# A change to a kernel

A Trainium2 kernel in Tile for eight cores. Each change is traced through the code before it is run; then its result is given, and at the end why.

## The inputs

From the reference program:

~~~python
D_MODEL = 1024
BATCH = 1
SEQ = 512
DEPTH = 2
HEAD_DIM = 64
N_HEADS = D_MODEL // HEAD_DIM
MOBA_HEADS = N_HEADS // 4
DIL_HEADS = N_HEADS - MOBA_HEADS
SB_HEAD_DIM = 128
SB_HEADS = D_MODEL // SB_HEAD_DIM
MOBA_BLOCK = 256
MOBA_TOPK = 3
DILATED_PAIRS = ((128, 1), (512, 4), (2048, 16))
Q_BLOCK = 128
SB_GROUP_BLOCKS = 8
SB_CUM = 64
FFN_DIM = ((8 * D_MODEL // 3 + 127) // 128) * 128
CONV_WIDTH = 3
ROPE_THETA = 10000.0
LN_EPS = 1e-5
N_EVEN = (DEPTH + 1) // 2
N_ODD = DEPTH // 2
DEEPNORM_ALPHA = (2 * DEPTH) ** 0.25
DEEPNORM_BETA = (8 * DEPTH) ** -0.25
kernel_name = "hybrid_moba_dilated_stickbreak_convffn"
_drawn_inputs = setup_float32
def setup_float32(seed: int = 0) -> dict:
    key = jax.random.key(0)
    ks = jax.random.split(key, 20)
    D, F = D_MODEL, FFN_DIM
    sd = D ** -0.5
    def qkv_weight(k0, n):
        a, b, c = jax.random.split(k0, 3)
        wq = jax.random.normal(a, (n, D, D), jnp.float32) * sd
        wk = jax.random.normal(b, (n, D, D), jnp.float32) * sd
        wv = jax.random.normal(c, (n, D, D), jnp.float32) * sd * DEEPNORM_BETA
        return jnp.concatenate([wq, wk, wv], axis=-1)
    return {
        "x": jax.random.normal(ks[0], (BATCH, SEQ, D), jnp.float32),
        "w_qkv_ab": qkv_weight(ks[1], N_EVEN),
        "w_o_ab": jax.random.normal(ks[2], (N_EVEN, D, D), jnp.float32) * sd * DEEPNORM_BETA,
        "w_qkv_c": qkv_weight(ks[3], N_ODD),
        "w_o_c": jax.random.normal(ks[4], (N_ODD, D, D), jnp.float32) * sd * DEEPNORM_BETA,
        "ln_mix_g": 1.0 + 0.02 * jax.random.normal(ks[5], (DEPTH, D), jnp.float32),
        "ln_mix_b": 0.02 * jax.random.normal(ks[6], (DEPTH, D), jnp.float32),
        "w_up": jax.random.normal(ks[7], (DEPTH, D, 2 * F), jnp.float32) * sd * DEEPNORM_BETA,
        "conv_w": jax.random.normal(ks[8], (DEPTH, CONV_WIDTH, 2 * F), jnp.float32) * CONV_WIDTH ** -0.5,
        "conv_b": 0.01 * jax.random.normal(ks[9], (DEPTH, 2 * F), jnp.float32),
        "w_down": jax.random.normal(ks[10], (DEPTH, F, D), jnp.float32) * F ** -0.5 * DEEPNORM_BETA,
        "ln_ffn_g": 1.0 + 0.02 * jax.random.normal(ks[11], (DEPTH, D), jnp.float32),
        "ln_ffn_b": 0.02 * jax.random.normal(ks[12], (DEPTH, D), jnp.float32),
    }
def setup_float32(seed=0):
    import zlib
    import numpy as np
    out = dict(_drawn_inputs(seed))
    spreads = {}
    factors = {'conv_b': 29.443}
    for name, (base, spread) in spreads.items():
        noise = np.random.default_rng([zlib.crc32(name.encode()), seed]).standard_normal(out[name].shape)
        drawn = base * np.exp(spread * noise) if base else spread * noise
        out[name] = __import__('jax').numpy.asarray(drawn.astype(out[name].dtype))
    for name, factor in factors.items():
        out[name] = (out[name] * factor).astype(out[name].dtype)
    return out
def setup_inputs():
    return {k: jnp.asarray(v).astype(jnp.bfloat16) for k, v in setup_float32(0).items()}
~~~

## The kernel

This version passes the check below. Lines that stand in the diff are not repeated here, as marked.

~~~python
import numpy as np
import ml_dtypes
from concourse import mybir, bass
import concourse.tile as tile
BF = mybir.dt.bfloat16
F32 = mybir.dt.float32
ACT = mybir.ActivationFunctionType
ALU = mybir.AluOpType
AX = mybir.AxisListType
G8 = [list(range(8))]
S, D, F = 512, 1024, 2816
FS = F // 8
ALPHA = float((2 * 2) ** 0.25)
EPS = 1e-5
NEG = -1.0e30
def input_shard_spec():
    return {}
def _tables():
    bf = ml_dtypes.bfloat16
    ident = np.eye(128, dtype=np.float32)
    rot = np.zeros((128, 128), np.float32)
    for h in range(2):
        for d in range(32):
            rot[h * 64 + d + 32, h * 64 + d] = -1.0
            rot[h * 64 + d, h * 64 + d + 32] = 1.0
    jj = np.arange(128)
    tri = np.where(jj[:, None] >= jj[None, :], -1.0, 0.0)
    ones = np.full((128, 128), -1.0)
    strict = np.where(jj[:, None] < jj[None, :], 0.0, NEG)
    mean = np.full((128, 128), 1.0 / D)
    cst = np.stack([ident, rot, tri, ones, strict, mean], 1).astype(bf)
    diff = 384 + np.arange(128)[:, None] - np.arange(512)[None, :]
    causal = diff >= 0
    cnt = ((diff <= 128) & causal).astype(np.int32) + (causal & (diff % 4 == 0)) + (causal & (diff % 16 == 0))
    lg = np.where(cnt > 0, np.log(np.maximum(cnt, 1).astype(np.float64)), NEG)
    hi = lg.astype(np.float32).astype(bf)
    lo = np.where(cnt > 0, lg - hi.astype(np.float64), 0.0).astype(np.float32).astype(bf)
    dil = np.stack([hi, lo], 1)
    mob = np.stack([np.where(causal, 0.0, NEG).astype(bf), np.zeros((128, 512), bf)], 1)
    masks = np.stack([mob, mob] + [dil] * 6, 0)
    inv = 1.0 / (10000.0 ** (np.arange(0, 64, 2, dtype=np.float32) / 64.0))
    ang = np.arange(S, dtype=np.float32)[None, :] * inv.astype(np.float32)[:, None]
    c = np.tile(np.cos(ang), (4, 1)).astype(np.float32)
    s = np.tile(np.sin(ang), (4, 1)).astype(np.float32)
    rope = np.stack([c, s], 1)
    return cst, masks, rope
def kernel(tc, ins, outs):
    import contextlib
    nc = tc.nc
    cst_np, mask_np, rope_np = _tables()
    cst_d = nc.inline_tensor(cst_np, name="cst_tab")
    mask_d = nc.inline_tensor(mask_np, name="mask_tab")
    rope_d = nc.inline_tensor(rope_np, name="rope_tab")
    x_in = ins["x"]
    out = outs[0]
    NOSYNC = mybir.DependencyInfo(mybir.DependencyClass.NoSync, mybir.DependencyReason.DATA)
    SYNC = mybir.DependencyInfo(mybir.DependencyClass.Sync, mybir.DependencyReason.DATA)
    with contextlib.ExitStack() as es:
        cp = es.enter_context(tc.sbuf_pool(name="const", bufs=1))
        wp = es.enter_context(tc.sbuf_pool(name="weights", bufs=1))
        ap = es.enter_context(tc.sbuf_pool(name="acts", bufs=1))
        w2p = es.enter_context(tc.sbuf_pool(name="work", bufs=2))
        w3p = es.enter_context(tc.sbuf_pool(name="work3", bufs=3))
        psu = es.enter_context(tc.psum_pool(name="psu", bufs=5))
        pso = es.enter_context(tc.psum_pool(name="pso", bufs=2))
        pss = es.enter_context(tc.psum_pool(name="pss", bufs=1))
        def psum_u(name, shape=(128, 512), dt=F32):
            return psu.tile(list(shape), dt, name=name, tag="u")
        cst = cp.tile([128, 6, 128], BF, name="cst")
        xall = ap.tile([128, 2, 8 * 512], BF, name="xall", tag="xall")
        xn = xall[:, 0, :].rearrange("p (t d) -> p t d", t=4)
        xo = ap.tile([64, D], BF, name="xo")
        mask = cp.tile([128, 2, 512], BF, name="mask")
        rope = cp.tile([128, 2, 512], F32, name="rope")
        nc.sync.dma_start(out=cst[:], in_=cst_d[:, :, :])
        for t in range(4):
            nc.sync.dma_start(out=xn[:, t, :], in_=x_in[0, t * 128:(t + 1) * 128, :])
        pid = nc.sync.partition_id()
        wqkv, wo, wup, wdn = [None] * 2, [None] * 2, [None] * 2, [None] * 2
        def dma(after=None, **kw):
            d = nc.sync.dma_start(**kw)
# ... lines 82 to 93 stand in the diff
            w = wp.tile([128, 8, D], BF, name=f"wo{l}", tag=f"wo{l}")
            for h in range(4):
# ... lines 96 to 105 stand in the diff
            w = wp.tile([128, 3, D], BF, name=f"wdn{l}")
# ... lines 107 to 114 stand in the diff
        prow = cp.tile([8, D], BF, name="prow")
        for i, n in enumerate(["ln_mix_g", "ln_mix_b", "ln_ffn_g", "ln_ffn_b"]):
            dma(out=prow[2 * i:2 * i + 2, :], in_=ins[n][:, :])
        crow = cp.tile([16, FS], BF, name="crow")
        for j in range(2):
            dma(out=crow[6 * j:6 * j + 6, :],
# ... lines 121 to 137 stand in the diff
        vpad = ap.tile([128, 4, 4, 64], BF, name="vpad")
        nc.gpsimd.memset(vpad[:], 0.0)
        qpad = ap.tile([128, 2, 512], BF, name="qpad")
        nc.gpsimd.memset(qpad[:], 0.0)
        def warmup(n, name):
# ... lines 143 to 164 stand in the diff
            for t in range(4):
                nc.tensor.transpose(pt[:, t * 128:(t + 1) * 128], xn[:, t, c * 128:(c + 1) * 128], ident)
            if c % 2 == 0:
                nc.vector.tensor_copy(xT[:, c, :], pt[:])
            else:
# ... lines 170 to 176 stand in the diff
            for c in range(8):
# ... lines 178 to 184 stand in the diff
            for c in range(3):
                n = 128 if c < 2 else 96
                nc.tensor.transpose(pp[0:n, 64 + c * 16:80 + c * 16], crow[:, c * 128:c * 128 + n], cst[0:16, 0, 0:16])
# ... lines 188 to 195 stand in the diff
                inc = cc.remote_dma_broadcast_einops(dst, src, remote_sem=r, rearrange="R p S f -> S p R f")
                cc.wait_inc(r, inc, acquire=[dst])
                return cc.last_trigger
        def allgather(dst, src, st):
            with tc.collective(replica_groups=G8, shared_outs=[dst], sems=1, stream=st) as cc:
                (r,) = cc.sems
                inc = cc.remote_dma_broadcast_einops(dst, src, remote_sem=r, repeat="R p f -> S p R f")
# ... lines 203 to 236 stand in the diff
            nc.scalar.copy(oT[:, 128:256], o_ps[:, 128:256])
            oA = w2p.tile([128, 8, 32], BF, name=f"oA{l}{h}", tag="oA")
            trig = a2a(oA[:], oT[:].rearrange("p (s f) -> p s f", s=8), STR[h])
            m_ps = pso.tile([128, 512], F32, name=f"m{l}{h}", tag="o")
            for c in range(8):
# ... lines 242 to 286 stand in the diff
                ps = psum_u(f"dn{l}{h}_{c2}")
                for ci in range(2):
                    c = 2 * c2 + ci
                    for j in range(3):
# ... lines 291 to 316 stand in the diff
        def rope_mm(j, cs):
            p2 = psum_u(f"rp{j}")
            nc.tensor.matmul(p2[:], lhsT=ident, rhs=cs[0][:], start=True, stop=False)
            nc.tensor.matmul(p2[:], lhsT=rot, rhs=cs[1][:], start=False, stop=True)
            return p2
        kT = ap.tile([128, 512], BF, name="kT")
        cs0 = proj0(0)
        cs1 = proj0(1)
        p2 = rope_mm(0, cs0)
        nc.scalar.mul(qpad[0:64, 0, :], p2[0:64, :], 0.125)
        nc.scalar.mul(qpad[64:128, 1, :], p2[64:128, :], 0.125)
        pv = psum_u("v0")
        for t in range(4):
            for k in range(8):
                nc.tensor.matmul(pv[:, t * 128:(t + 1) * 128], lhsT=xT[:, k, t * 128:(t + 1) * 128], rhs=wqkv[0][:, k, 2, :],
                                 start=(k == 0), stop=(k == 7))
        p2 = rope_mm(1, cs1)
        nc.scalar.copy(kT[:], p2[:])
        nc.vector.tensor_copy(vpad[:, :, 0:4:3, :], pv[:].rearrange("p (t h d) -> p t h d", t=4, h=2))
        nmx = cp.tile([128, 8], F32, name="nmx")
        sm = cp.tile([128, 8], F32, name="sm")
        rs = cp.tile([128, 8], F32, name="rsm")
        def attn0(hf):
            o_ps = pso.tile([128, 512], F32, name=f"oT0_{hf}", tag="o")
            qts = (0, 1) if hf == 0 else (2, 3)
            Ps, dgs = {}, {}
            for h in range(2):
                for qt in qts:
                    W = (qt + 1) * 128
                    s_ps = psum_u(f"s{h}{qt}")
                    c0 = (3 - qt) * 128
                    nc.tensor.matmul(s_ps[:, 0:W], lhsT=ident, rhs=mask[:, 0, c0:512], start=True, stop=False)
                    nc.tensor.matmul(s_ps[:, 0:W], lhsT=ident, rhs=mask[:, 1, c0:512], start=False, stop=False)
                    nc.tensor.matmul(s_ps[:, 0:W], lhsT=qpad[:, h, qt * 128:(qt + 1) * 128], rhs=kT[:, 0:W],
# ... lines 351 to 357 stand in the diff
                    nc.vector.tensor_scalar(dg[:], ident, rs[:, i:i + 1], None, op0=ALU.mult)
                    Ps[h, qt], dgs[h, qt] = P, dg
            nk = qts[1] + 1
            for h in range(2):
                for kb in range(nk):
                    pt2 = psum_u(f"pt{hf}{h}{kb}")
                    lo = max(kb, qts[0])
                    o0 = (lo - qts[0]) * 128
                    for qt in range(lo, qts[1] + 1):
                        nc.tensor.matmul(pt2[:, (qt - qts[0]) * 128:(qt - qts[0] + 1) * 128],
                                         lhsT=Ps[h, qt][:, kb * 128:(kb + 1) * 128], rhs=dgs[h, qt][:], start=True, stop=True)
                    PT = w3p.tile([128, 256], BF, name=f"PT{hf}{h}{kb}", tag="cc")
                    if kb % 2 == 0:
                        nc.scalar.copy(PT[:, o0:256], pt2[:, o0:256])
                    else:
                        nc.vector.tensor_copy(PT[:, o0:256], pt2[:, o0:256])
                    nc.tensor.matmul(o_ps[:, o0:256], lhsT=vpad[:, kb, 2 * h:2 * h + 2, :].rearrange("p a b -> p (a b)"),
                                     rhs=PT[:, o0:256], start=(h == 0 and kb == 0), stop=(h == 1 and kb == nk - 1),
                                     skip_group_check=True)
            return o_ps
# ... lines 378 to 415 stand in the diff
            nc.vector.tensor_copy(v1[:, 2 * h:2 * h + 2, :].rearrange("p a b -> p (a b)"), pv1[:, 0:256])
        def attn1(hf):
            Q0 = 256 * hf
            groups = [[1, 0]] if hf == 0 else [[3, 2], [1, 0]]
            o_ps = pso.tile([128, 512], F32, name=f"oT1_{hf}", tag="o")
            zs, spans = [], {}
            for gi, g in enumerate(groups):
                z = psum_u(f"z{hf}{gi}")
                off = 0
                for n_, kb in enumerate(g):
                    q0 = max(Q0, kb * 128)
                    wd = Q0 + 256 - q0
                    spans[kb] = (gi, off, q0, wd)
                    diag = kb * 128 >= Q0
                    if diag:
                        nc.tensor.matmul(z[:, off:off + 128], lhsT=ident, rhs=strict, start=(n_ == 0), stop=False,
                                         skip_group_check=True)
                    nc.tensor.matmul(z[:, off:off + wd], lhsT=kT1[:, kb * 128:kb * 128 + 128], rhs=qT1[:, q0:q0 + wd],
                                     start=(n_ == 0 and not diag), stop=True, skip_group_check=True)
                    off += wd
                zs.append((z, off))
            sps = []
            first = True
            for gi, g in enumerate(groups):
                z, Wt = zs[gi]
                mn = w2p.tile([128, 512], F32, name=f"mn{hf}{gi}", tag="mn")
                nc.vector.tensor_scalar(mn[:, 0:Wt], z[:, 0:Wt], 40.0, None, op0=ALU.min)
                act(mn[:, 0:Wt], mn[:, 0:Wt], ACT.Exp)
                act(mn[:, 0:Wt], mn[:, 0:Wt], ACT.Ln, bias=one_t[:])
                spt = w2p.tile([128, 512], BF, name=f"sp{hf}{gi}", tag="spt")
                nc.vector.tensor_tensor(spt[:, 0:Wt], mn[:, 0:Wt], z[:, 0:Wt], op=ALU.max)
                sps.append(spt)
                for kb in g:
                    _, off, q0, wd = spans[kb]
                    for k2 in range(kb + 1, (2 if hf == 0 else 4)):
                        gi2, off2, q2, wd2 = spans[k2]
                        nc.tensor.matmul(z[:, off + q2 - q0:off + wd], lhsT=mones, rhs=sps[gi2][:, off2:off2 + wd2],
                                         start=False, stop=False, skip_group_check=True)
                    nc.tensor.matmul(z[:, off:off + wd], lhsT=tri, rhs=spt[:, off:off + wd], start=False, stop=True,
                                     skip_group_check=True)
                a = w2p.tile([128, 512], BF, name=f"a{hf}{gi}", tag="a")
                act(a[:, 0:Wt], z[:, 0:Wt], ACT.Exp)
                for kb in g:
                    _, off, q0, wd = spans[kb]
                    nc.tensor.matmul(o_ps[:, q0 - Q0:256], lhsT=v1[:, kb, :], rhs=a[:, off:off + wd],
                                     start=first, stop=(kb == 0), skip_group_check=True)
                    first = False
            return o_ps
        qkv1(0, ga)
# ... lines 465 to 474 stand in the diff
                nc.tensor.transpose(po[0:32, c * 128:(c + 1) * 128], x4b[:, c, :], ident)
            on = w2p.tile([32, D], BF, name=f"on{h}", tag="on")
            nc.vector.tensor_copy(on[:, 0:512], po[0:32, 0:512])
            nc.scalar.copy(on[:, 512:1024], po[0:32, 512:1024])
# ... lines 479 to 485 stand in the diff
~~~

## The check

Each version is built for the chip and then run in the instruction-level simulator with its race detector on. The run must end, and the outputs must be finite and agree with the reference within bounds. A version can fail by a data race, a semaphore race, a deadlock, NaN or inf, wrong values, a read of memory that it has not written, or a refusal by the build. The simulator fills memory that was never written with NaN and refuses most reads of bytes that still belong to an earlier tile. Tile gives a tile its slot at its first write; tiles of one tag take their slots in the order in which the code first writes them, while other ready work may be reordered; a deadlock over slots is found when the kernel is built. The race detector takes semaphore waits and drains, with what follows from them, as order. Queue order serves between TensorE's matmuls and transposes, except in the row-tile case below; on another engine it does not order a compute instruction's write after an earlier compute instruction's read, whatever the distance. It also counts as data races, when nothing orders them, two engines on one PSUM bank and 32-partition quadrant, reads included; two matmuls from different row tiles of one tiling mode into one bank and quadrant; and two Pool instructions in which different Q7 cores both read or both write the same 16 partitions, the cores being counted from each operand's start partition. A wait on an engine's compute instruction covers its earlier compute instructions. Most reads of SBUF or PSUM bytes last written under another tensor's name are refused, padding included.

## Change 1, to the kernel above

~~~diff
--- before.py
+++ after.py
@@ -82,12 +82,14 @@
             if after is not None:
                 tc.add_manual_dep(d.ins, after.ins.name, SYNC, reason="load gate")
             return d
-        def load_wqkv(l, after=None):
+        def load_wqkv(l, after=None, rope_first=None):
             src = ins["w_qkv_ab"] if l == 0 else ins["w_qkv_c"]
             w = wp.tile([128, 8, 3, 128], BF, name=f"wqkv{l}")
             for j in range(3):
                 dma(after, out=w[:, :, j, :],
                     in_=src[0, :, bass.ds(pid * 128 + j * D, 128)].rearrange("(c p) n -> p c n", p=128))
+                if j == 0 and rope_first is not None:
+                    rope_first()
             wqkv[l] = w
         def load_wo(l, after=None):
             src = ins["w_o_ab"] if l == 0 else ins["w_o_c"]
@@ -96,10 +98,10 @@
                 dma(after, out=w[:, 2 * h:2 * h + 2, :],
                     in_=src[0, 256 * h:256 * h + 256, :].rearrange("(c p) n -> p c n", p=128))
             wo[l] = w
-        def load_wup(l, after=None):
+        def load_wup(l, after=(None, None)):
             w = wp.tile([128, 8, 2, FS], BF, name=f"wup{l}")
             for j in range(2):
-                dma(after, out=w[:, :, j, :],
+                dma(after[j], out=w[:, :, j, :],
                     in_=ins["w_up"][l, :, bass.ds(pid * FS + j * F, FS)].rearrange("(c p) n -> p c n", p=128))
             wup[l] = w
         def load_wdn(l, after=None):
@@ -107,8 +109,7 @@
             dma(after, out=w[:, 0:2, :], in_=ins["w_down"][l, bass.ds(pid * FS, 256), :].rearrange("(j p) d -> p j d", p=128))
             dma(after, out=w[0:96, 2, :], in_=ins["w_down"][l, bass.ds(pid * FS + 256, 96), :])
             wdn[l] = w
-        load_wqkv(0)
-        dma(out=rope[:], in_=rope_d[:, :, :])
+        load_wqkv(0, rope_first=lambda: dma(out=rope[:], in_=rope_d[:, :, :]))
         dma(out=mask[:], in_=mask_d[bass.ds(pid, 1), :, :, :].rearrange("o p a b -> (o p) a b"))
         for h in range(2):
             dma(out=xo[32 * h:32 * h + 32, :], in_=x_in[0, bass.ds(pid * 32 + 256 * h, 32), :])
@@ -121,17 +122,13 @@
                 in_=ins["conv_w"][:, :, bass.ds(pid * FS + j * F, FS)].rearrange("l j f -> (l j) f"))
             dma(out=crow[12 + 2 * j:14 + 2 * j, :], in_=ins["conv_b"][:, bass.ds(pid * FS + j * F, FS)])
         load_wo(0)
-        load_wup(0)
-        load_wdn(0)
         ident = cst[:, 0, :]
         rot = cst[:, 1, :]
         tri = cst[:, 2, :]
         mones = cst[:, 3, :]
         strict = cst[:, 4, :]
         mean_w = cst[:, 5, :]
-        eps_t = cp.tile([128, 1], F32, name="eps_t")
         one_t = cp.tile([128, 1], F32, name="one_t")
-        nc.vector.memset(eps_t[:], EPS)
         nc.vector.memset(one_t[:], 1.0)
         warm = cp.tile([128, 512], BF, name="warm")
         nc.vector.memset(warm[:], 0.0)
@@ -143,22 +140,12 @@
             ps = psum_u(f"warm_{name}")
             for _ in range(n):
                 nc.tensor.matmul(ps[:], lhsT=warm[:, 0:128], rhs=warm[:], start=True, stop=True)
-        tab = {"pre": None, "name": None, "used": []}
-        def table(name):
-            if tab["name"] == name:
-                return
-            pre = nc.scalar.preload_act_table_set(name)
-            for u in tab["used"]:
-                tc.add_manual_dep(pre.ins, u.name, NOSYNC, reason="act table")
-            tab.update(pre=pre, name=name, used=[])
+        pre = nc.scalar.preload_act_table_set("natural_log_exp_and_others")
         def act(o, i, func, **kw):
-            table("silu_and_others" if func == ACT.Silu else "natural_log_exp_and_others")
             a_ = nc.scalar.activation(o, i, func, **kw)
-            tc.add_manual_dep(a_.ins, tab["pre"].ins.name, NOSYNC, reason="act table")
-            tab["used"].append(a_.ins)
+            tc.add_manual_dep(a_.ins, pre.ins.name, NOSYNC, reason="act table")
             return a_
-        table("natural_log_exp_and_others")
-        warmup(8, "w0")
+        warmup(6, "w0")
         xT = xall[:, 1, :].rearrange("p (c t) -> p c t", c=8)
         for c in range(8):
             pt = psum_u(f"xt{c}", dt=BF)
@@ -170,7 +157,13 @@
                 nc.scalar.copy(xT[:, c, :], pt[:])
         par = cp.tile([128, 8, 8], F32, name="par")
         cpm = cp.tile([128, 3, 16], F32, name="cpm")
+        parb = cp.tile([128, 8, 8], BF, name="parb")
         gb = cp.tile([128, 8, 8, 32], BF, name="gb")
+        ncb = cp.tile([128, 3, 4], F32, name="ncb")
+        ub = [[ap.tile([128, 514], BF, name=f"ub{c}{j}") for j in range(2)] for c in range(3)]
+        for c in range(3):
+            for j in range(2):
+                nc.gpsimd.memset(ub[c][j][:, 0:2], 0.0)
         res0 = [ap.tile([128, 8, 32], F32, name=f"res0{h}") for h in range(2)]
         def setup_params():
             pt = psum_u("xo_t", dt=BF)
@@ -178,7 +171,7 @@
                 nc.tensor.transpose(pt[:, c * 64:(c + 1) * 64], xo[:, c * 128:(c + 1) * 128], cst[0:64, 0, 0:64])
             pv_ = pt[:].rearrange("p (c h t) -> p c h t", c=8, h=2)
             for h in range(2):
-                nc.vector.tensor_copy(res0[h][:], pv_[:, :, h, :])
+                nc.scalar.mul(res0[h][:], pv_[:, :, h, :], ALPHA)
             pp = psum_u("pp_t", dt=BF)
             for c in range(8):
                 nc.tensor.transpose(pp[:, c * 8:(c + 1) * 8], prow[:, c * 128:(c + 1) * 128], cst[0:8, 0, 0:8])
@@ -188,8 +181,33 @@
             nc.vector.tensor_copy(par[:].rearrange("p a b -> p (a b)"), pp[:, 0:64])
             nc.vector.tensor_copy(cpm[:, 0:2, :].rearrange("p a b -> p (a b)"), pp[:, 64:96])
             nc.vector.tensor_copy(cpm[0:96, 2, :], pp[0:96, 96:112])
+            nc.vector.tensor_copy(parb[:], par[:])
+            nc.vector.tensor_scalar(ncb[:, 0:2, :], cpm[:, 0:2, 12:16], -1.0, None, op0=ALU.mult)
+            nc.vector.tensor_scalar(ncb[0:96, 2, :], cpm[0:96, 2, 12:16], -1.0, None, op0=ALU.mult)
             for i in range(8):
                 nc.gpsimd.tensor_copy(gb[:, i, :, :], par[:, :, i:i + 1].broadcast_to([128, 8, 32]))
+        dgt = {}
+        def conv_diags(l):
+            for c in range(3):
+                n = 128 if c < 2 else 96
+                for j in range(2):
+                    for i in range(3):
+                        d = cp.tile([128, 128], BF, name=f"dt{l}{c}{j}{i}", tag=f"dt{c}{j}{i}")
+                        nc.gpsimd.tensor_scalar(d[0:n, 0:n], ident[0:n, 0:n], cpm[0:n, c, 6 * j + 3 * l + i:6 * j + 3 * l + i + 1],
+                                                None, op0=ALU.mult)
+                        dgt[l, c, j, i] = d
+        wrows = {}
+        def weight_rows(name, w, gi, width):
+            t = cp.tile([2, width], BF, name=f"wr_{name}")
+            half = width // 2
+            for k2 in range(2):
+                ps = psum_u(f"wr_{name}{k2}")
+                for k in range(8):
+                    nc.tensor.matmul(ps[0:2, 0:half], lhsT=parb[:, k, gi:gi + 3:2],
+                                     rhs=w[:, k].rearrange("p j n -> p (j n)")[:, k2 * half:(k2 + 1) * half],
+                                     start=(k == 0), stop=(k == 7))
+                nc.scalar.copy(t[:, k2 * half:(k2 + 1) * half], ps[0:2, 0:half])
+            wrows[name] = t
         def a2a(dst, src, st):
             with tc.collective(replica_groups=G8, shared_outs=[dst], sems=1, stream=st) as cc:
                 (r,) = cc.sems
@@ -203,34 +221,72 @@
                 cc.wait_inc(r, inc, acquire=[dst])
                 return cc.last_trigger
         STR = ["sa", "sb"]
-        def layer_norm(tag, h, m_ps, res, gi, bi):
-            y = w2p.tile([128, 256], F32, name=f"y_{tag}", tag="ln_y")
+        def stats(tag, yb):
+            sq = w2p.tile([128, 256], BF, name=f"sq_{tag}", tag="ln_sq")
+            nc.scalar.activation(sq[:], yb[:], ACT.Square)
+            st = pss.tile([128, 64], F32, name=f"st_{tag}", tag="s")
+            for c in range(8):
+                nc.tensor.matmul(st[:, 0:32], lhsT=mean_w, rhs=yb[:, c * 32:(c + 1) * 32], start=(c == 0), stop=(c == 7))
+            for c in range(8):
+                nc.tensor.matmul(st[:, 32:64], lhsT=mean_w, rhs=sq[:, c * 32:(c + 1) * 32], start=(c == 0), stop=(c == 7))
+            nm = w2p.tile([128, 32], F32, name=f"nm_{tag}", tag="ln_nm")
+            v = w2p.tile([128, 32], F32, name=f"v_{tag}", tag="ln_v")
+            nc.vector.tensor_scalar(nm[:], st[:, 0:32], -1.0, None, op0=ALU.mult)
+            nc.vector.tensor_tensor(v[:], nm[:], nm[:], op=ALU.mult)
+            nc.vector.tensor_tensor(v[:], st[:, 32:64], v[:], op=ALU.subtract)
+            nc.vector.tensor_scalar(v[:], v[:], 0.0, EPS, op0=ALU.max, op1=ALU.add)
+            act(v[:], v[:], ACT.Ln)
+            return nm, v
+        def norm_send(tag, h, m_ps, rx, gi, bi):
             yb = w2p.tile([128, 256], BF, name=f"yb_{tag}", tag="ln_yb")
-            st = pss.tile([128, 32], F32, name=f"st_{tag}", tag="s")
-            nc.vector.scalar_tensor_tensor(y[:], res[:].rearrange("p a b -> p (a b)"), ALPHA, m_ps[:, 0:256],
-                                           op0=ALU.mult, op1=ALU.add)
-            nc.scalar.copy(yb[:], y[:])
-            for c in range(8):
-                nc.tensor.matmul(st[:], lhsT=mean_w, rhs=yb[:, c * 32:(c + 1) * 32], start=(c == 0), stop=(c == 7))
-            yc = w2p.tile([128, 8, 32], F32, name=f"yc_{tag}", tag="ln_yc")
-            sq = w2p.tile([128, 256], BF, name=f"sq_{tag}", tag="ln_sq")
-            nc.vector.tensor_tensor(yc[:], y[:].rearrange("p (a b) -> p a b", a=8),
-                                    st[:].unsqueeze(1).broadcast_to([128, 8, 32]), op=ALU.subtract)
-            nc.scalar.activation(sq[:], yc[:].rearrange("p a b -> p (a b)"), ACT.Square)
-            st2 = pss.tile([128, 32], F32, name=f"st2_{tag}", tag="s")
-            for c in range(8):
-                nc.tensor.matmul(st2[:], lhsT=mean_w, rhs=sq[:, c * 32:(c + 1) * 32], start=(c == 0), stop=(c == 7))
-            t1 = w2p.tile([128, 8, 32], F32, name=f"t1_{tag}", tag="ln_t1")
-            nc.vector.tensor_tensor(t1[:], yc[:], gb[:, gi, :, :], op=ALU.mult)
+            yg = w2p.tile([128, 256], BF, name=f"yg_{tag}", tag="ln_yg")
+            xg = w2p.tile([128, 8, 8, 32], BF, name=f"xg_{tag}", tag="xg")
+            sg = w2p.tile([128, 8, 96], BF, name=f"sg_{tag}", tag="lsg")
+            msg = w2p.tile([128, 96], BF, name=f"msg_{tag}", tag="msg")
+            rxf = rx[:].rearrange("p a b -> p (a b)")
+            nc.vector.tensor_tensor(yb[:], rxf, m_ps[:, 0:256], op=ALU.add)
+            nc.vector.tensor_tensor(yg[:], yb[:], gb[:, gi, :, :].rearrange("p a b -> p (a b)"), op=ALU.mult)
+            with tc.collective(replica_groups=G8, shared_outs=[xg[:], sg[:]], sems=2, stream=STR[h]) as cc:
+                r1, r2 = cc.sems
+                xgf = xg[:].rearrange("p r c t -> p r (c t)")
+                inc = cc.remote_dma_broadcast_einops(xgf, yg[:], remote_sem=r1, repeat="R p f -> S p R f")
+                trig = cc.last_trigger
+                cc.wait_inc(r1, inc, acquire=[xg[:]])
+                nm, v = stats(tag, yb)
+                rstd = msg[:, 0:64].bitcast(F32)
+                act(rstd, v[:], ACT.Exp, scale=-0.5)
+                act(msg[:, 64:96], v[:], ACT.Exp, scale=0.5)
+                nc.vector.tensor_copy(msg[0:1, 64:96], nm[0:1, :])
+                inc = cc.remote_dma_broadcast_einops(sg[:], msg[:], remote_sem=r2, repeat="R p f -> S p R f")
+                cc.wait_inc(r2, inc, acquire=[sg[:]])
+            yf = w2p.tile([128, 8, 32], F32, name=f"yf_{tag}", tag="ln_yf")
+            nc.vector.tensor_tensor(yf[:].rearrange("p a b -> p (a b)"), rxf, m_ps[:, 0:256], op=ALU.add)
+            rn = w2p.tile([128, 8, 32], F32, name=f"rn_{tag}", tag=f"ln_rn{h}")
+            bc = [128, 8, 32]
+            nc.gpsimd.tensor_tensor(yf[:], yf[:], nm[:].unsqueeze(1).broadcast_to(bc), op=ALU.add)
+            nc.gpsimd.tensor_tensor(yf[:], yf[:], rstd.unsqueeze(1).broadcast_to(bc), op=ALU.mult)
+            nc.gpsimd.tensor_tensor(yf[:], yf[:], gb[:, gi, :, :], op=ALU.mult)
+            nc.gpsimd.tensor_tensor(yf[:], yf[:], gb[:, bi, :, :], op=ALU.add)
+            nc.gpsimd.tensor_scalar(rn[:], yf[:], ALPHA, None, op0=ALU.mult)
+            return rn, (xg, sg), trig
+        def final_norm(tag, h, m_ps, rx, gi, bi):
+            yb = w2p.tile([128, 256], BF, name=f"yb_{tag}", tag="ln_yb")
+            yf = w2p.tile([128, 8, 32], F32, name=f"yf_{tag}", tag="ln_yf")
+            rxf = rx[:].rearrange("p a b -> p (a b)")
+            nc.vector.tensor_tensor(yb[:], rxf, m_ps[:, 0:256], op=ALU.add)
+            nc.vector.tensor_tensor(yf[:].rearrange("p a b -> p (a b)"), rxf, m_ps[:, 0:256], op=ALU.add)
+            nm, v = stats(tag, yb)
+            bc = [128, 8, 32]
             rstd = w2p.tile([128, 32], F32, name=f"rs_{tag}", tag="ln_rs")
-            act(rstd[:], st2[:], ACT.Ln, bias=eps_t[:])
-            act(rstd[:], rstd[:], ACT.Exp, scale=-0.5)
-            xr = w2p.tile([128, 8, 32], F32, name=f"xr_{tag}", tag=f"ln_xr{h}")
-            xb = w2p.tile([128, 8, 32], BF, name=f"xb_{tag}", tag=f"ln_xb{h}")
-            nc.vector.tensor_tensor(t1[:], t1[:], rstd[:].unsqueeze(1).broadcast_to([128, 8, 32]), op=ALU.mult)
-            nc.vector.tensor_tensor(xb[:], t1[:], gb[:, bi, :, :], op=ALU.add)
-            nc.gpsimd.tensor_tensor(xr[:], t1[:], gb[:, bi, :, :], op=ALU.add)
-            return xr, xb
+            act(rstd[:], v[:], ACT.Exp, scale=-0.5)
+            nc.vector.tensor_tensor(yf[:], yf[:], nm[:].unsqueeze(1).broadcast_to(bc), op=ALU.add)
+            nc.vector.tensor_tensor(yf[:], yf[:], gb[:, gi, :, :], op=ALU.mult)
+            nc.vector.tensor_tensor(yf[:], yf[:], rstd[:].unsqueeze(1).broadcast_to(bc), op=ALU.mult)
+            xb = w2p.tile([128, 8, 32], BF, name=f"xb_{tag}", tag="ln_xb")
+            nc.vector.tensor_tensor(xb[:], yf[:], gb[:, bi, :, :], op=ALU.add)
+            return xb
+        def rstd_of(sg, n=128):
+            return sg[0:n, :, 0:64].bitcast(F32)
         def out_proj(l, h, o_ps, res):
             oT = w2p.tile([128, 256], BF, name=f"oT{l}{h}", tag="oT")
             nc.vector.tensor_copy(oT[:, 0:128], o_ps[:, 0:128])
@@ -242,45 +298,40 @@
                 for r in range(8):
                     nc.tensor.matmul(m_ps[:, c * 32:(c + 1) * 32], lhsT=wo[l][:, r, c * 128:(c + 1) * 128], rhs=oA[:, r, :],
                                      start=(r == 0), stop=(r == 7))
-            x1, x1b = layer_norm(f"m{l}{h}", h, m_ps, res, l, 2 + l)
-            xg = w2p.tile([128, 8, 8, 32], BF, name=f"xg{l}{h}", tag="xg")
-            trig2 = allgather(xg[:].rearrange("p r c t -> p r (c t)"), x1b[:].rearrange("p c t -> p (c t)"), STR[h])
-            return x1, xg, trig, trig2
-        carry = {}
-        def ffn_up(l, h, xg):
+            return m_ps, trig
+        def ffn_up(l, h, xs):
+            xg, sg = xs
             hT = w2p.tile([128, 3, 256], BF, name=f"hT{l}{h}", tag="hT")
-            last = None
             for c in range(3):
                 n = 128 if c < 2 else 96
-                cv = []
+                pss_ = []
                 for j in range(2):
                     ps = psum_u(f"up{l}{h}_{c}_{j}")
-                    cr = carry.get((l, c, j))
-                    if h == 0:
-                        nc.vector.memset(ps[0:n, 0:2], 0.0)
-                    else:
-                        nc.vector.tensor_copy(ps[0:n, 0:2], cr[0:n, :])
                     for k in range(8):
-                        nc.tensor.matmul(ps[0:n, 2:258], lhsT=wup[l][:, k, j, c * 128:c * 128 + n], rhs=xg[:, :, k, :],
-                                         start=(k == 0), stop=(k == 7))
-                    base = 6 * j + 3 * l
-                    w0, w1, w2 = (cpm[0:n, c, base + i:base + i + 1] for i in range(3))
-                    b = cpm[0:n, c, 12 + 2 * j + l:13 + 2 * j + l]
-                    t = w3p.tile([128, 256], F32, name=f"ct{l}{h}_{c}_{j}", tag="ct")
-                    nc.scalar.activation(t[0:n, :], ps[0:n, 2:258], ACT.Identity, bias=b, scale=w2)
-                    nc.vector.scalar_tensor_tensor(t[0:n, :], ps[0:n, 1:257], w1, t[0:n, :], op0=ALU.mult, op1=ALU.add)
-                    o = w3p.tile([128, 256], BF, name=f"cc{l}{h}_{c}_{j}", tag="cc")
-                    nc.vector.scalar_tensor_tensor(o[0:n, :], ps[0:n, 0:256], w0, t[0:n, :], op0=ALU.mult, op1=ALU.add)
-                    if h == 0:
-                        cr = cp.tile([128, 2], F32, name=f"cr{l}{c}{j}")
-                        nc.scalar.copy(cr[0:n, :], ps[0:n, 256:258])
-                        carry[(l, c, j)] = cr
-                    cv.append(o)
-                sg = w2p.tile([128, 256], BF, name=f"sg{l}{h}_{c}", tag="sg")
-                act(sg[0:n, :], cv[0][0:n, :], ACT.Silu)
-                last = nc.vector.tensor_tensor(hT[0:n, c, :], sg[0:n, :], cv[1][0:n, :], op=ALU.mult)
-            return hT, last
-        def ffn_down(l, h, hT, res):
+                        nc.tensor.matmul(ps[0:n, 0:256], lhsT=wup[l][:, k, j, c * 128:c * 128 + n], rhs=xg[:, :, k, :],
+                                         start=(k == 0), stop=False)
+                    pss_.append(ps)
+                for j in range(2):
+                    ps = pss_[j]
+                    nc.tensor.matmul(ps[0:n, 0:256], lhsT=wrows[f"up{l}"][:, j * FS + c * 128:j * FS + c * 128 + n],
+                                     rhs=sg[0:2, :, 64:96], start=False, stop=True)
+                    u = ub[c][j]
+                    nc.vector.tensor_tensor(u[0:n, 2 + 256 * h:258 + 256 * h].rearrange("p (r t) -> p r t", r=8),
+                                            ps[0:n, 0:256].rearrange("p (r t) -> p r t", r=8), rstd_of(sg, n), op=ALU.mult)
+                    for i in range(3):
+                        nc.tensor.matmul(ps[0:n, 256:512], lhsT=dgt[l, c, j, i][0:n, 0:n],
+                                         rhs=u[0:n, 256 * h + i:256 * h + i + 256], start=(i == 0), stop=(i == 2))
+                cg, cv = (p[0:n, 256:512] for p in pss_)
+                e = w3p.tile([128, 256], F32, name=f"e{l}{h}_{c}", tag="e")
+                v = w3p.tile([128, 256], F32, name=f"vv{l}{h}_{c}", tag="vv")
+                act(e[0:n, :], cg, ACT.Exp, scale=-1.0, bias=ncb[0:n, c, l:l + 1])
+                nc.scalar.activation(v[0:n, :], cv, ACT.Identity, bias=cpm[0:n, c, 14 + l:15 + l])
+                nc.vector.scalar_tensor_tensor(v[0:n, :], cg, cpm[0:n, c, 12 + l:13 + l], v[0:n, :], op0=ALU.add, op1=ALU.mult)
+                nc.vector.tensor_scalar(e[0:n, :], e[0:n, :], 1.0, 3.0e38, op0=ALU.add, op1=ALU.min)
+                nc.vector.reciprocal(e[0:n, :], e[0:n, :])
+                nc.vector.tensor_tensor(hT[0:n, c, :], e[0:n, :], v[0:n, :], op=ALU.mult)
+            return hT
+        def ffn_down(l, h, hT):
             sb = w2p.tile([128, 8, 8, 32], BF, name=f"sb{l}{h}", tag="sb")
             rb = w2p.tile([128, 8, 8, 32], BF, name=f"rb{l}{h}", tag="rb")
             for c2 in range(4):
@@ -291,26 +342,23 @@
                         n = 128 if j < 2 else 96
                         nc.tensor.matmul(ps[:, ci * 256:(ci + 1) * 256], lhsT=wdn[l][0:n, j, c * 128:(c + 1) * 128],
                                          rhs=hT[0:n, j, :], start=(j == 0), stop=(j == 2))
-                for ci in range(2):
-                    c = 2 * c2 + ci
-                    src = ps[:, ci * 256:(ci + 1) * 256].rearrange("p (s t) -> p s t", s=8)
-                    if ci == 0:
-                        nc.vector.tensor_copy(sb[:, :, c, :], src)
-                    else:
-                        nc.scalar.copy(sb[:, :, c, :], src)
+                src = ps[:].rearrange("p (c s t) -> p s c t", c=2, s=8)
+                if c2 % 2 == 0:
+                    nc.scalar.copy(sb[:, :, 2 * c2:2 * c2 + 2, :], src)
+                else:
+                    nc.vector.tensor_copy(sb[:, :, 2 * c2:2 * c2 + 2, :], src)
             trig = a2a(rb[:].rearrange("p r c t -> p r (c t)"), sb[:].rearrange("p s c t -> p s (c t)"), STR[h])
             m_ps = pso.tile([128, 512], F32, name=f"f{l}{h}", tag="o")
             for r in range(8):
                 nc.tensor.matmul(m_ps[:, 0:256], lhsT=ident, rhs=rb[:, r, :, :].rearrange("p c t -> p (c t)"),
                                  start=(r == 0), stop=(r == 7))
-            x2, x2b = layer_norm(f"f{l}{h}", h, m_ps, res, 4 + l, 6 + l)
-            return x2, x2b, trig
+            return m_ps, trig
         def proj0(j):
             ps = psum_u(f"qk{j}")
             for k in range(8):
                 nc.tensor.matmul(ps[:], lhsT=wqkv[0][:, k, j, :], rhs=xT[:, k, :], start=(k == 0), stop=(k == 7))
-            c1 = w2p.tile([128, 512], BF, name=f"rc{j}", tag="rc")
-            s1 = w2p.tile([128, 512], BF, name=f"rs{j}", tag="rs")
+            c1 = w2p.tile([128, 512], BF, name=f"rc{j}", tag="spt")
+            s1 = w2p.tile([128, 512], BF, name=f"rs{j}", tag="a")
             nc.vector.tensor_tensor(c1[:], ps[:], rope[:, 0, :], op=ALU.mult)
             nc.vector.tensor_tensor(s1[:], ps[:], rope[:, 1, :], op=ALU.mult)
             return c1, s1
@@ -351,7 +399,7 @@
                                      start=False, stop=True)
                     i = h * 4 + qt
                     nc.vector.tensor_reduce(nmx[:, i:i + 1], s_ps[:, 0:W], axis=AX.X, op=ALU.max, negate=True)
-                    P = ap.tile([128, 512], BF, name=f"P{h}{qt}")
+                    P = ap.tile([128, 512], BF, name=f"P{h}{qt}", tag=f"P{h}{qt}")
                     act(P[:, 0:W], s_ps[:, 0:W], ACT.Exp, bias=nmx[:, i:i + 1], accum_out=sm[:, i:i + 1])
                     nc.vector.reciprocal(rs[:, i:i + 1], sm[:, i:i + 1])
                     dg = ap.tile([128, 128], BF, name=f"dg{h}{qt}")
@@ -378,38 +426,45 @@
         o_a = attn0(0)
         setup_params()
         o_b = attn0(1)
-        xa, xga, trig, _ = out_proj(0, 0, o_a, res0[0])
+        conv_diags(0)
+        m_a, trig_a = out_proj(0, 0, o_a, res0[0])
+        load_wup(0, after=(trig_a, trig_a))
+        ra, xga, _ = norm_send("m00", 0, m_a, res0[0], 0, 2)
+        m_b, trig_b = out_proj(0, 1, o_b, res0[1])
+        load_wdn(0, after=trig_b)
+        weight_rows("up0", wup[0], 0, 704)
+        rb_, xgb, trig = norm_send("m01", 1, m_b, res0[1], 0, 2)
         load_wqkv(1, after=trig)
-        xb_, xgb, _, trig2 = out_proj(0, 1, o_b, res0[1])
-        hTa, la = ffn_up(0, 0, xga)
-        load_wo(1, after=la)
-        hTb, lb = ffn_up(0, 1, xgb)
-        load_wup(1, after=lb)
-        def gather2(l, h, x2b):
-            xg = w2p.tile([128, 8, 8, 32], BF, name=f"xh{l}{h}", tag="xh")
-            allgather(xg[:].rearrange("p r c t -> p r (c t)"), x2b[:].rearrange("p c t -> p (c t)"), STR[h])
-            return xg
-        xa2, xa2b, _ = ffn_down(0, 0, hTa, xa)
-        ga = gather2(0, 0, xa2b)
-        xb2, xb2b, trigd = ffn_down(0, 1, hTb, xb_)
-        load_wdn(1, after=trigd)
-        gb_ = gather2(0, 1, xb2b)
-        qT1 = ap.tile([128, 512], BF, name="qT1")
-        kT1 = ap.tile([128, 512], BF, name="kT1")
-        v1 = ap.tile([128, 4, 128], BF, name="v1")
-        vT1 = ap.tile([128, 512], BF, name="vT1")
-        def qkv1(h, xg):
+        load_wo(1, after=trig)
+        hTa = ffn_up(0, 0, xga)
+        hTb = ffn_up(0, 1, xgb)
+        m_a, _ = ffn_down(0, 0, hTa)
+        ra, ga, _ = norm_send("f00", 0, m_a, ra, 4, 6)
+        weight_rows("qkv", wqkv[1], 4, 384)
+        m_b, _ = ffn_down(0, 1, hTb)
+        rb_, gb_, trig = norm_send("f01", 1, m_b, rb_, 4, 6)
+        load_wup(1, after=(trig, trig))
+        load_wdn(1, after=trig)
+        conv_diags(1)
+        qT1 = ap.tile([128, 512], BF, name="qT1", tag="P00")
+        kT1 = ap.tile([128, 512], BF, name="kT1", tag="P10")
+        v1 = ap.tile([128, 4, 128], BF, name="v1", tag="P01")
+        vT1 = ap.tile([128, 512], BF, name="vT1", tag="P11")
+        def qkv1(h, xs):
+            xg, sg = xs
             cs = slice(256 * h, 256 * h + 256)
             for j in range(3):
                 ps = psum_u(f"qkv1_{h}{j}")
                 for k in range(8):
-                    nc.tensor.matmul(ps[:, 0:256], lhsT=wqkv[1][:, k, j, :], rhs=xg[:, :, k, :], start=(k == 0), stop=(k == 7))
+                    nc.tensor.matmul(ps[:, 0:256], lhsT=wqkv[1][:, k, j, :], rhs=xg[:, :, k, :], start=(k == 0), stop=False)
+                nc.tensor.matmul(ps[:, 0:256], lhsT=wrows["qkv"][:, j * 128:(j + 1) * 128], rhs=sg[0:2, :, 64:96],
+                                 start=False, stop=True)
+                dst = (qT1, kT1, vT1)[j][:, cs].rearrange("p (r t) -> p r t", r=8)
+                src = ps[:, 0:256].rearrange("p (r t) -> p r t", r=8)
                 if j == 0:
-                    nc.scalar.mul(qT1[:, cs], ps[:, 0:256], float(128 ** -0.5))
-                elif j == 1:
-                    nc.vector.tensor_copy(kT1[:, cs], ps[:, 0:256])
+                    nc.vector.scalar_tensor_tensor(dst, src, float(128 ** -0.5), rstd_of(sg), op0=ALU.mult, op1=ALU.mult)
                 else:
-                    nc.scalar.copy(vT1[:, cs], ps[:, 0:256])
+                    nc.vector.tensor_tensor(dst, src, rstd_of(sg), op=ALU.mult)
             pv1 = psum_u(f"v1p{h}", dt=BF)
             for t in range(2):
                 nc.tensor.transpose(pv1[:, t * 128:(t + 1) * 128], vT1[:, (2 * h + t) * 128:(2 * h + t + 1) * 128], ident)
@@ -465,10 +520,13 @@
         o_a = attn1(0)
         qkv1(1, gb_)
         o_b = attn1(1)
-        xa, xga, _, _ = out_proj(1, 0, o_a, xa2)
-        xb_, xgb, _, _ = out_proj(1, 1, o_b, xb2)
-        hTa, _ = ffn_up(1, 0, xga)
-        hTb, _ = ffn_up(1, 1, xgb)
+        m_a, _ = out_proj(1, 0, o_a, ra)
+        ra, xga, _ = norm_send("m10", 0, m_a, ra, 1, 3)
+        weight_rows("up1", wup[1], 1, 704)
+        m_b, _ = out_proj(1, 1, o_b, rb_)
+        rb_, xgb, _ = norm_send("m11", 1, m_b, rb_, 1, 3)
+        hTa = ffn_up(1, 0, xga)
+        hTb = ffn_up(1, 1, xgb)
         def finish(h, x4b):
             po = psum_u(f"out{h}", (128, 1024), BF)
             for c in range(8):
@@ -479,7 +537,7 @@
             og = (wp if h == 0 else ap).tile([32, 8, D], BF, name=f"og{h}", tag="wo0" if h == 0 else "xall")
             allgather(og[:], on[:], STR[h])
             nc.sync.dma_start(out=out[0, 256 * h:256 * h + 256, :].rearrange("(r t) d -> t r d", t=32), in_=og[:])
-        _, xf, _ = ffn_down(1, 0, hTa, xa)
-        finish(0, xf)
-        _, xf, _ = ffn_down(1, 1, hTb, xb_)
-        finish(1, xf)
+        m_a, _ = ffn_down(1, 0, hTa)
+        finish(0, final_norm("f10", 0, m_a, ra, 5, 7))
+        m_b, _ = ffn_down(1, 1, hTb)
+        finish(1, final_norm("f11", 1, m_b, rb_, 5, 7))
~~~

### Trace

1. Hunks in the diff's order:
- Loads: `load_wqkv` gains `rope_first`. `load_wup` takes a pair of gates. The layer 0 `wup`/`wdn` loads move behind triggers.
- `eps_t` goes. `table()` becomes one preload of the log/exp set. Warmup falls to 6.
- New tiles are `parb`, `ncb` and `ub` (six of 514 columns). `res0` is scaled by ALPHA.
- `conv_diags` (tags `dt{c}{j}{i}`) and `weight_rows` (`wr_*`) are added.
- `layer_norm` becomes `stats`, `norm_send` (one collective, two semaphores, tags `xg`, `lsg`, `msg`) and `final_norm`.
- `ffn_up` does the convolution on TensorE in columns 256:512 of the projection bank. `ffn_down` evacuates whole banks.
- `rc`/`rs` use tags `spt`/`a`. qT1, kT1, v1 and vT1 use tags P00, P10, P01 and P11.
- `qkv1` and the call order follow.

2. Loads. `dma(after[j], ...)` with `(trig_a, trig_a)` gives each half a gate. `trig_a` comes from `a2a`, whose sources are `oT` and earlier work, none needing `wup0`. `weight_rows("up0")` is the first reader and stands later. `wdn0` waits for `trig_b`, the layer 1 `wqkv`/`wo` loads for the m01 trigger, `wup1`/`wdn1` for f01's. No gate depends on a weight it delays: m01 reads `wo0`, which is ungated, and f01 reads `wdn0`. `rope` is loaded before `proj0` reads it. No cycle appears.

3. Is any removed name still read? `eps_t` was the bias of the removed `Ln`; EPS is now added by `tensor_scalar(..., 0.0, EPS, op0=ALU.max, op1=ALU.add)`. `Silu` is gone, so Exp and Ln are the only `act` functions printed. The Trainium skill's ScalarE page on activation LUTs says one set holds exp and ln, and that a function missing from the active set gives a wrong result without a fault. It names square among the 1-ULP functions; Square and Identity are cheap functions of the kind it calls filler. The old code ran Square with this same set active. A wrong table is unlikely.

4. Parameter order. `prow` rows are mix_g 0,1; mix_b 2,3; ffn_g 4,5; ffn_b 6,7. `parb[:, k, gi:gi+3:2]` with gi=0 takes columns 0,2; gi=4 takes 4,6; gi=1 takes 1,3: gain, then shift, of one layer. `parb` is written in `setup_params`, before the first `weight_rows`. For up, width 704 gives half 352; output `ps[0:2, 0:352]` fits a bank, and two trips fill 0:704. For qkv the halves are 192 of 384. The flattened (j n) order matches the reads `j * FS + c * 128` and `j * 128`.

5. Algebra of `norm_send`. With yg = y·g, W^T(norm) = rstd·(W^T yg − mean·W^T g + std·W^T b). `msg[:, 64:96]` is filled with std by Exp at 0.5 of ln(var), then row 0 becomes `nm`, the negative mean. `rhs=sg[0:2, :, 64:96]` therefore has row 0 = −mean against gain and row 1 = std against shift. It agrees. rstd is multiplied in on evacuation. The residual `rn` is ALPHA times the normed value, and `res0` carries ALPHA too, so the sum `rxf + m_ps` matches the old scaled add.

6. `stats`. st columns 0:32 form one group, which ends before 32:64 begins. The second `start=True` clears the bank's written-bits but leaves data, as the Trainium skill's PSUM page states; nothing accumulates on 0:32 again. VectorE reads come under Tile's bank ordering. `tensor_tensor(v, st[:, 32:64], v)` has one PSUM input. Variance as E[y²]−mean² cancels little, since the mean is near zero against a variance of order one. `max` with 0 guards Ln.

7. Is every byte sent written? `msg` has 96 bf16 columns: 0:64 as 32 fp32 `rstd` on all 128 partitions, 64:96 on all 128. `yg` is full. `sg` row pitch is 192 bytes, 48 fp32, so the fp32 view `sg[0:n, :, 0:64].bitcast(F32)` is [n, 8, 32] and aligned. The low half of an fp32 can look like a bf16 NaN, but no printed engine operation reads those columns as bf16; only the transfer carries them. Whether a transfer is scanned for such patterns is not shown.

8. The collective. `shared_outs=[xg[:], sg[:]]` names both landing tiles, and each broadcast has its own semaphore, r1 and r2. All cores send `yg` before any wait on r1, and `stats` needs no remote data, so the second send depends only on local work. No increment serves two waits.

9. Slots. `xg` and `lsg` have two: m00, m01, f00, f01, m10, m11. f00 takes m00's after `ffn_up(0,0)`, written earlier in the code; f01 takes m01's after `ffn_up(0,1)`; m10 takes f00's after `qkv1(0)`; m11 takes f01's after `qkv1(1)`. No tile waits on a later reader. `ln_rn{h}`: m00 is read by f00, f00 by m10, two slots. `o`: o_a and o_b fill two; `m_a` follows o_a's copies to `oT`; `m_b` needs o_b's copies or `m_a`'s two reads, all earlier.

10. Retagged tiles. P00 to P11 are last read in `attn0`, before `qkv1`. `attn1(0)` reads `qT1` and `kT1` columns 0:256 and v1 blocks 0 and 1, written by `qkv1(0)`; `attn1(1)` reads the rest after `qkv1(1)`. No byte left under P's name is read. `rc`/`rs` fill all 512 columns.

11. `ffn_up` at c=0, h=0: `ps[0:128, 0:256]` takes eight K=128 matmuls and the K=2 one. Is K=2 a second row tile? Both operands start at partition 0, so no different row position of one mode writes the bank. VectorE writes `u[2:258]`. Convolution i=0 reads 0:256, i=2 reads 2:258; columns 0:2 are zeros from the Pool memset. h=1 writes 258:514 and reads 256:512 for i=0, with 256:258 from h=0. At c=2, n=96: reads and writes stay in rows 0:96, and `d[0:n, 0:n]` covers the 96×96 operand. Tap i at offset i matches the old w0 on `ps[0:256]`. The index `6*j + 3*l + i` matches `crow`. For l=1, columns 0:2 stay zero.

12. PSUM sharing there: `start=(i == 0)` on 256:512 clears bits after group 0:256 has stopped and been read. ACT reads `cg` for Exp and VectorE reads it later: same bank, serialized by Tile. `scalar_tensor_tensor(v, cg, ..., v)` has one PSUM tensor. Two of five `u` tiles are held per c.

13. Gate. e = exp(−cg − b) from `ncb` column l, which is `cpm` 12+l negated; v adds 14+l; (cg+b)·v/(1+e) is silu times value. With conv_b near 0.3 and unit-order values, exp does not overflow.

14. `conv_diags(1)` reuses the `dt` slots after both layer 0 `ffn_up` calls. Pool operands all start at partition 0, so Q7 cores keep their own partitions. GpSimd touches no PSUM: `yf` is summed on VectorE first.

15. `ffn_down`: bank column ci·256 + s·32 + t maps by `(c s t) -> p s c t` to `sb[:, s, 2*c2+ci, t]`. Correct.

16. Space: `xh` (8 KiB), the `rc`/`rs` tags, the q/k/v tiles and several norm tiles go. `ub`, `dt`, `wr_*`, `lsg`, `e` and `vv` come at about the same size.

17. No fault stands. The riskiest new access is the `sg` transfer carrying fp32 bytes in a bf16 tile, closed by `rstd_of` reading them back only as fp32. What remains open is the compute inside the collective block and that bit-pattern question. The forecast is a pass.

Verdict before the run: it passes the check (chance of passing: 77 in 100).

### Result

The version produced NaN or inf.

~~~text
concourse.bass_interp.WorkerFailure: Worker process crashed during simulation: 4 (exit code 1), 6 (exit code 1), 7 (exit code 1)
Worker 4 raised bass_rust.NonfiniteError: msg_m01_761 has 128 nan elements, 1.0416666666666665%
(The other workers' errors are in this exception's `raised`, and on stderr.)
~~~

## Trying a fix

The message counts 128 NaN elements in `msg_m01_761`, 1.0417% of 128 × 96. That is one bf16 column over all partitions. `mean_w` gives every partition the same statistics, so one token's `rstd` bits repeat 128 times. A true NaN in `v` would also spoil the standard deviation column, giving more than 128. What remains is the low half of a finite fp32 with all eight bf16 exponent bits set, as likely as 1 in 128 per value. The added line that sends `msg[:]` as bf16 exposes it. Step 7 named the pattern but left the scan open. A repair must transfer an element type under which every word is finite. Fp32 tiles do so: a pair of finite bf16 values also makes a finite fp32. The same slip covers `sg`.

~~~diff
--- before.py
+++ after.py
@@ -242,6 +242,6 @@
             yg = w2p.tile([128, 256], BF, name=f"yg_{tag}", tag="ln_yg")
             xg = w2p.tile([128, 8, 8, 32], BF, name=f"xg_{tag}", tag="xg")
-            sg = w2p.tile([128, 8, 96], BF, name=f"sg_{tag}", tag="lsg")
-            msg = w2p.tile([128, 96], BF, name=f"msg_{tag}", tag="msg")
+            sg = w2p.tile([128, 8, 48], F32, name=f"sg_{tag}", tag="lsg")
+            msg = w2p.tile([128, 48], F32, name=f"msg_{tag}", tag="msg")
             rxf = rx[:].rearrange("p a b -> p (a b)")
             nc.vector.tensor_tensor(yb[:], rxf, m_ps[:, 0:256], op=ALU.add)
@@ -254,8 +254,8 @@
                 cc.wait_inc(r1, inc, acquire=[xg[:]])
                 nm, v = stats(tag, yb)
-                rstd = msg[:, 0:64].bitcast(F32)
+                rstd = msg[:, 0:32]
                 act(rstd, v[:], ACT.Exp, scale=-0.5)
-                act(msg[:, 64:96], v[:], ACT.Exp, scale=0.5)
-                nc.vector.tensor_copy(msg[0:1, 64:96], nm[0:1, :])
+                act(msg[:, 32:48].bitcast(BF), v[:], ACT.Exp, scale=0.5)
+                nc.vector.tensor_copy(msg[0:1, 32:48].bitcast(BF), nm[0:1, :])
                 inc = cc.remote_dma_broadcast_einops(sg[:], msg[:], remote_sem=r2, repeat="R p f -> S p R f")
                 cc.wait_inc(r2, inc, acquire=[sg[:]])
@@ -287,5 +287,5 @@
             return xb
         def rstd_of(sg, n=128):
-            return sg[0:n, :, 0:64].bitcast(F32)
+            return sg[0:n, :, 0:32]
         def out_proj(l, h, o_ps, res):
             oT = w2p.tile([128, 256], BF, name=f"oT{l}{h}", tag="oT")
@@ -315,5 +315,5 @@
                     ps = pss_[j]
                     nc.tensor.matmul(ps[0:n, 0:256], lhsT=wrows[f"up{l}"][:, j * FS + c * 128:j * FS + c * 128 + n],
-                                     rhs=sg[0:2, :, 64:96], start=False, stop=True)
+                                     rhs=sg[0:2, :, 32:48].bitcast(BF), start=False, stop=True)
                     u = ub[c][j]
                     nc.vector.tensor_tensor(u[0:n, 2 + 256 * h:258 + 256 * h].rearrange("p (r t) -> p r t", r=8),
@@ -458,5 +458,5 @@
                 for k in range(8):
                     nc.tensor.matmul(ps[:, 0:256], lhsT=wqkv[1][:, k, j, :], rhs=xg[:, :, k, :], start=(k == 0), stop=False)
-                nc.tensor.matmul(ps[:, 0:256], lhsT=wrows["qkv"][:, j * 128:(j + 1) * 128], rhs=sg[0:2, :, 64:96],
+                nc.tensor.matmul(ps[:, 0:256], lhsT=wrows["qkv"][:, j * 128:(j + 1) * 128], rhs=sg[0:2, :, 32:48].bitcast(BF),
                                  start=False, stop=True)
                 dst = (qT1, kT1, vT1)[j][:, cs].rearrange("p (r t) -> p r t", r=8)
~~~

The transfer now sees fp32 words: genuine `rstd` values, and pairs of finite bf16 values whose upper member sets a finite exponent. Both tiles keep 192 bytes per row, so slots, counts and layout stay. The new risk is the cast from fp32 to the narrower bf16 view, especially on the strided `sg` slice read by the matmuls. A fault in the parts after m01, hidden by the early stop, could also show; neither outweighs the exact match of the count. Chance of passing: 80 in 100.

The patched version passed the check.

The run confirms that fp32 tiles pass; a chip run was not made. The patch only quietens the check: the same bytes travel, in the same order, and nothing is given up. "As likely as 1 in 128 per value" is wrong: eight fixed exponent bits make it about 1 in 256. "A repair must" is too strong, since separate tiles could also serve. The cast on the strided `sg` slice built and ran; no other place needs mending.

## Why change 1 failed

The rule is that contents sent as bf16 are judged for NaN or inf as bf16, even where they hold packed fp32; whether the dtype in which the tile is declared or the one in which it is viewed decides, the runs do not tell, for the send used both as bf16. It comes from the message, which names the tile but not the instruction at which it was judged. Before the change `rstd` had an F32 tile of its own and only bf16 results were sent. Six sends on eight cores carry 1536 numbers, so about six hits are expected.

On a chip only the checker objects: the transfer is a copy, `rstd_of` reads columns 0:64 as fp32 and the matmul reads only 64:96 (not run).

The trace in hindsight. Step 7 reached the very place, then left the matter at "Whether a transfer is scanned for such patterns is not shown". The stated check lists NaN or inf among its failures, and both tiles were declared `BF`. What was missing was the count: about 1 in 256 over 1536 numbers makes a hit nearly certain. Step 17 both called the access closed by `rstd_of` and left it open, then forecast a pass; reading back as fp32 says nothing about how the tile is judged in between.

Step 3 leaned on the old code running Square under the same set, and step 16 closed the space question without a sum. Neither produced the reported failure, and the patched version passed with both as they were.

To carry over. Where fp32 numbers are packed into a tile declared bf16 through a bitcast, count how many low halves can read as NaN or inf in bf16; declaring the tile fp32 and viewing the finite bf16 part inside it avoids the objection.
